# A change to a kernel

A Trainium2 kernel in Tile. Each change is traced through the code before it is run; then its result is given, and at the end why.

## The inputs

From the reference program:

~~~python
D_MODEL = 1024
BATCH = 1
SEQ = 1024
DEPTH = 2
LRU_WIDTH = D_MODEL
LRU_BLOCKS = 8
LRU_BLOCK = LRU_WIDTH // LRU_BLOCKS
CONV_WIDTH = 4
LRU_C = 8.0
HEAD_DIM = 64
N_Q_HEADS = D_MODEL // HEAD_DIM
N_KV_HEADS = 2
GQA_GROUP = N_Q_HEADS // N_KV_HEADS
ATTN_WIDTH = N_Q_HEADS * HEAD_DIM
KV_WIDTH = N_KV_HEADS * HEAD_DIM
WINDOW = 128
REL_BUCKETS = 32
REL_MAX_DIST = 128
CHUNK = 128
GMLP_WIDTH = 2 * D_MODEL
GMLP_GROUPS = 8
GMLP_GROUP_DIM = GMLP_WIDTH // GMLP_GROUPS
EPS = 1e-6
N_EVEN = (DEPTH + 1) // 2
N_ODD = DEPTH // 2
IN_A_SPLITS = (LRU_WIDTH, LRU_WIDTH, ATTN_WIDTH, KV_WIDTH, KV_WIDTH, ATTN_WIDTH)
IN_A_WIDTH = sum(IN_A_SPLITS)
OUT_A_WIDTH = LRU_WIDTH + ATTN_WIDTH
IN_C_WIDTH = 3 * GMLP_WIDTH
kernel_name = "hybrid_rglru_swa_sink_chunked_gmlp"
~~~

The reference program's inputs, by name, type and shape:

~~~text
x: float32 [1, 1024, 1024]
norm_a: float32 [1, 1024]
w_in_a: float32 [1, 1024, 4352]
conv_w: float32 [1, 4, 1024]
conv_b: float32 [1, 1024]
gate_a_w: float32 [1, 8, 128, 128]
gate_a_b: float32 [1, 1024]
gate_x_w: float32 [1, 8, 128, 128]
gate_x_b: float32 [1, 1024]
lru_lambda: float32 [1, 1024]
q_norm_g: float32 [1, 64]
k_norm_g: float32 [1, 64]
sinks: float32 [1, 16]
w_out_a: float32 [1, 2048, 1024]
rel_bias: float32 [32, 16]
norm_c: float32 [1, 1024]
w_in_c: float32 [1, 1024, 6144]
ln_v_g: float32 [1, 2048]
ln_v_b: float32 [1, 2048]
spatial_w: float32 [1, 8, 128, 128]
spatial_b: float32 [1, 8, 128]
w_out_c: float32 [1, 2048, 1024]
~~~

## The kernel

This version passes the check below. Parts that the changes do not touch are left out, as marked.

~~~python
import math
from contextlib import ExitStack
import numpy as np
import concourse.bass as bass
import concourse.tile as tile
from concourse import mybir
from concourse.masks import make_identity
from concourse._compat import with_exitstack
F32 = mybir.dt.float32
F32R = mybir.dt.float32r
AF = mybir.ActivationFunctionType
ALU = mybir.AluOpType
AX = mybir.AxisListType
ET = mybir.EngineType
P = 128
S = 1024
D = 1024
NT = S // P
KT = D // P
HD = 64
NH = 16
NKV = 2
EPS = 1e-6
SPLIT_STEPS = {2: 7, 3: 8, 4: 9, 6: 10}
NEG = -1.0e30
C_ZA, C_GA, C_Q, C_K, C_V, C_GB = 0, 1024, 2048, 3072, 3200, 3328
W_IN_A = 4352
GW = 2048
NDIST = 383
R_CONV_W, R_CONV_B, R_GAB, R_GXB, R_LAM = 0, 32, 40, 48, 56
N_ROWS = 64
def bc(ap, pos, n):
    dims = [list(d) for d in ap.ap]
    dims.insert(pos, [0, n])
    return bass.AP(tensor=ap.tensor, offset=ap.offset, ap=dims)
def flip(ap):
    dims = [list(d) for d in ap.ap]
    step, n = dims[-1]
    dims[-1] = [-step, n]
    return bass.AP(tensor=ap.tensor, offset=ap.offset + step * (n - 1), ap=dims)
def rows_bc(ap, n):
    return bass.AP(tensor=ap.tensor, offset=ap.offset, ap=[[0, P], [1, n]])
# ... lines 43 to 47 left out
):
    nc = tc.nc
    ctx.enter_context(tc.manual_schedule(engines={ET.PE}))
    w_in_a, w_out_a, w_in_c, w_out_c = w_in_a[0], w_out_a[0], w_in_c[0], w_out_c[0]
    x, out = x[0], out[0]
    const = ctx.enter_context(tc.tile_pool(name="const", bufs=1))
    big = ctx.enter_context(tc.tile_pool(name="big", bufs=16))
    wpool = ctx.enter_context(tc.tile_pool(name="wpool", bufs=5))
    rawpool = ctx.enter_context(tc.tile_pool(name="rawpool", bufs=2))
    ps = ctx.enter_context(tc.tile_pool(name="ps", bufs=8, space=bass.MemoryType.PSUM))
    dram = ctx.enter_context(tc.tile_pool(name="dram", bufs=1, space=bass.MemoryType.DRAM))
    def bank(name):
        return ps.tile([P, 512], F32, tag="p", name=name)
    def big_tile(dt, name):
        return big.tile([P, 2048], dt, tag="m", name=name)
    specs = []
    index = {}
    def add_spec(key, src):
        index[key] = len(specs)
        specs.append(src)
    def cols_k4(w, kh, c0):
        return w[kh * 512:(kh + 1) * 512, c0:c0 + 256].rearrange("(k p) c -> p k c", p=P)
    def cols_k8(w, c0):
        return w[:, c0:c0 + P].rearrange("(k p) c -> p k c", p=P)
    def cols_k2(w, r0, c0):
        return w[r0:r0 + 256, c0:c0 + 512].rearrange("(k p) c -> p k c", p=P)
# ... lines 74 to 89 left out
    def fetch_weights(i):
        for j in range(len(raws), min(i, last_spec[0]) + 1):
            raws[j] = rawpool.tile([P, specs[j].shape[1], specs[j].shape[2]], F32, tag="raw", name=f"raw{j}")
            nc.sync.dma_start(out=raws[j], in_=specs[j])
    def load_weights(i, prefetch=True):
        for j in range(len(wtiles), min(i, last_spec[0]) + 1):
            fetch_weights(j)
            hi = wpool.tile(list(raws[j].shape), F32R, tag="wh", name=f"wh{j}")
            lo = wpool.tile(list(raws[j].shape), F32R, tag="wl", name=f"wl{j}")
            nc.scalar.copy(out=hi, in_=raws[j])
            nc.vector.tensor_tensor(out=lo, in0=raws[j], in1=hi.bitcast(F32), op=ALU.subtract)
            wtiles.append((hi, lo))
            if prefetch:
                fetch_weights(j + 2)
    def weight(*key):
        i = index[key]
        load_weights(i + ahead[0])
        return wtiles[i]
    def mm3(acc, lh, ll, rh, rl, first, last, shared=False):
        nc.tensor.matmul(acc, lhsT=lh, rhs=rh, start=first, stop=False, skip_group_check=shared)
        nc.tensor.matmul(acc, lhsT=lh, rhs=rl, start=False, stop=False, skip_group_check=shared)
        nc.tensor.matmul(acc, lhsT=ll, rhs=rh, start=False, stop=last, skip_group_check=shared)
    ident = const.tile([P, P], F32, name="ident")
    make_identity(nc, ident)
    half_neg = const.tile([P, 8], F32, name="half_neg")
    nc.vector.memset(half_neg, -0.5)
    pair_ones = const.tile([P, 2], F32, name="pair_ones")
# ... lines 117 to 119 left out
    def power_rsqrt(dst, mean, width, name):
        m = small.tile([P, width], F32, tag="rsq", name=name)
        nc.vector.tensor_scalar(out=m, in0=mean[0], scalar1=mean[1], scalar2=EPS, op0=ALU.mult, op1=ALU.add)
        nc.gpsimd.tensor_tensor(out=dst, in0=m, in1=half_neg[:, :width], op=ALU.pow)
    small = ctx.enter_context(tc.tile_pool(name="small", bufs=4))
    def norm_rs(xt, t, pool):
        xs = pool.tile([P, D], F32, tag="x4k", name=f"nxs{t}", bufs=3)
        ss = small.tile([P, 1], F32, tag="nss", name=f"nss{t}")
        nc.scalar.activation(out=xs, in_=xt, func=AF.Square, accum_out=ss)
        rs = small.tile([P, 1], F32, tag="nrs", name=f"nrs{t}")
        power_rsqrt(rs, (ss, 1.0 / D), 1, f"nm{t}")
        return xs, rs
    def norm_mul(xt, xs, rs, gain, parts=1):
        n = D // parts
        for i in range(parts):
            sl = slice(i * n, (i + 1) * n)
            nc.vector.scalar_tensor_tensor(out=xs[:, sl], in0=xt[:, sl], scalar=rs, in1=gain[:, sl],
                                           op0=ALU.mult, op1=ALU.mult)
    def h_tiles(tag):
        return [[[big_tile(F32R, f"{tag}{part}{i}{j}").rearrange("p (k s) -> p k s", k=4) for j in range(2)]
                 for i in range(2)] for part in "hl"]
    def h_at(hs, k, s0, n):
        return hs[k // 4][s0 // 512][:, k % 4, s0 % 512:s0 % 512 + n]
    def norm_transpose(xs, name, hh, hl, t):
        for i in range(2):
            pt = bank(f"pt{name}_{i}")
            for k in range(4):
                nc.tensor.transpose(pt[:, k * P:(k + 1) * P], xs[:, (4 * i + k) * P:(4 * i + k + 1) * P], ident)
            src = pt.rearrange("p (k s) -> p k s", k=4)
            c0 = (t % 4) * P
            dst_h = hh[i][t // 4][:, :, c0:c0 + P]
            dst_l = hl[i][t // 4][:, :, c0:c0 + P]
            nc.scalar.copy(out=dst_h, in_=src)
            nc.vector.tensor_tensor(out=dst_l, in0=src, in1=dst_h.bitcast(F32), op=ALU.subtract)
    def proj_stationary_w(acc, key, hh, hl, s0, k0=0, k1=8):
        wh, wl = weight(*key)
        for k in range(k0, k1):
            mm3(acc, wh[:, k, :], wl[:, k, :], h_at(hh, k, s0, 512), h_at(hl, k, s0, 512),
                k == 0, k == 7)
    hh, hl = h_tiles("h")
    cols = const.tile([P, N_ROWS], F32, name="cols")
    sink_bc = const.tile([P, NH], F32, name="sink_bc")
    gk2 = const.tile([P, HD], F32, name="gk2")
    c_full = const.tile([P, 8], F32, name="c_full")
    c_half = const.tile([P, 8], F32, name="c_half")
    rdram = dram.tile([NH, 384], F32, name="rdram")
    x1dram = dram.tile([S, D], F32, name="x1dram")
    vdram = dram.tile([8, P, NT, 256], F32, name="vdram")
    ydram = dram.tile([8, P, 2, S], F32, name="ydram")
    p0 = ExitStack()
    pre = p0.enter_context(tc.tile_pool(name="pre", bufs=1, reuse_waits="tile"))
    xps = {}
    def load_x(t):
        if t % 2 == 0:
            xps[t // 2] = big_tile(F32, f"xp{t // 2}").rearrange("p (t c) -> p t c", t=2)
        xt = xps[t // 2][:, t % 2, :]
        nc.sync.dma_start(out=xt, in_=x[t * P:(t + 1) * P, :])
        return xt
    manual = tc.manual_schedule(engines={ET.Activation, ET.DVE, ET.Pool, ET.SP})
    manual.__enter__()
    xts = [load_x(0), load_x(1)]
    gain_a = pre.tile([P, D], F32, name="gain_a")
# ... lines 182 to 184 left out
    gq_bc = pre.tile([P, HD], F32, name="gq_bc")
    gk_bc = pre.tile([P, HD], F32, name="gk_bc")
# ... lines 187 to 190 left out
    v_tiles = [big_tile(F32R, f"vt{i}")[:, :1536].rearrange("p (b h c) -> p b h c", b=4, h=NKV) for i in range(2)]
    def kv_pass(t, w_part, h_part, first, last):
        if first:
            kst[t] = bank(f"pk{t}")
        hs = (hh, hl)[h_part]
        for kh in range(2):
            w = weight("kv", kh)[w_part]
            for k in range(4):
                kk = kh * 4 + k
                nc.tensor.matmul(kst[t][:, :256], lhsT=h_at(hs, kk, t * P, P), rhs=w[:, k, :],
                                 start=first and kk == 0, stop=last and kk == 7)
    def kv_raw(t):
        kraw = pre.tile([P, 256], F32, tag="kraw", name=f"kraw{t}", bufs=2)
# ... lines 204 to 207 left out
        sq = pre.tile([P, P], F32, tag="ksq", name=f"ksq{t}", bufs=2)
        nc.vector.tensor_tensor(out=sq, in0=kraw[:, :P], in1=kraw[:, :P], op=ALU.mult)
        ss = small.tile([P, 2], F32, tag="kss", name=f"kss{t}")
        nc.vector.tensor_reduce(out=ss, in_=sq.rearrange("p (h d) -> p h d", d=HD), axis=AX.X, op=ALU.add)
        rs = small.tile([P, 2], F32, tag="krs", name=f"krs{t}")
# ... lines 213 to 215 left out
    def k_norm(t):
        kraw, rs = kst[t]
        kn = pre.tile([P, 2, HD], F32, tag="kn", name=f"kn{t}", bufs=2)
        for h in range(2):
            nc.vector.scalar_tensor_tensor(out=kn[:, h, :], in0=kraw[:, h * HD:(h + 1) * HD],
                                           scalar=rs[:, h:h + 1], in1=gk2, op0=ALU.mult, op1=ALU.mult)
        ks_h = pre.tile([P, 2, 2, HD], F32R, tag="ks_h", name=f"ks_h{t}", bufs=2)
        ks_l = pre.tile([P, 2, 2, HD], F32R, tag="ks_l", name=f"ks_l{t}", bufs=2)
        nc.scalar.copy(out=ks_h, in_=bc(kn, 2, 2))
        nc.gpsimd.tensor_tensor(out=ks_l, in0=bc(kn, 2, 2), in1=ks_h.bitcast(F32), op=ALU.subtract)
        kst[t] = ks_h, ks_l
    def k_transpose(t, ks_h, ks_l):
        pt = bank(f"pkt{t}")
        for h in range(2):
            for r, ks in enumerate((ks_h, ks_l)):
                nc.tensor.transpose(pt[:, (2 * h + r) * P:(2 * h + r + 1) * P],
                                    ks[:, h].bitcast(F32).rearrange("p r d -> p (r d)"), ident)
        for h in range(2):
            nc.scalar.copy(out=kt[h][:, :, t * P:(t + 1) * P],
                           in_=pt[:, h * 256:(h + 1) * 256].rearrange("p (r s) -> p r s", r=2))
    def col(r0, n):
        return cols[:, r0 + n:r0 + n + 1]
    rel_ext = pre.tile([33, NH], F32, name="rel_ext")
    oh = pre.tile([33, NDIST + 1], F32, name="oh")
    rows = pre.tile([N_ROWS, P], F32, name="rows")
    nc.vector.memset(rel_ext, NEG)
    def load_consts():
        nc.sync.dma_start(out=sink_bc, in_=rows_bc(sinks[0], NH))
        nc.sync.dma_start(out=rel_ext[0:32, :], in_=rel_bias)
        nc.sync.dma_start(out=oh, in_=onehot)
        for r0, src in ((R_CONV_B, conv_b), (R_GAB, gate_a_b), (R_GXB, gate_x_b), (R_LAM, lru_lambda)):
            nc.sync.dma_start(out=rows[r0:r0 + 8, :], in_=src[0].rearrange("(k p) -> k p", p=P))
        nc.sync.dma_start(out=rows[R_CONV_W:R_CONV_W + 32, :],
                          in_=conv_w[0].rearrange("w (k p) -> (w k) p", p=P))
    def tail_consts():
        pb = bank("pb")
        nc.tensor.matmul(pb[:NH, :NDIST + 1], lhsT=rel_ext, rhs=oh, start=True, stop=True)
        rsb = pre.tile([NH, NDIST + 1], F32, name="rsb")
        nc.vector.tensor_copy(out=rsb, in_=pb[:NH, :NDIST + 1])
        nc.sync.dma_start(out=rdram, in_=rsb)
        pr = bank("pr")
        nc.tensor.transpose(pr[:, :N_ROWS], rows, ident[:N_ROWS, :N_ROWS])
        nc.vector.tensor_copy(out=cols, in_=pr[:, :N_ROWS])
    gb_acc = {}
    yb = [None] * 4
    def gb_step(c, f, half, khalf):
        if yb[c] is None:
            yb[c] = big_tile(F32, f"yb{c}").rearrange("p (f s) -> p f s", f=2)
        if khalf == 0:
            gb_acc[0] = bank(f"gb{c}_{f}_{half}")
        acc = gb_acc[0]
        proj_stationary_w(acc, ("gb", 2 * c + f), hh, hl, half * 512, khalf * 4, khalf * 4 + 4)
        return (yb[c][:, f, half * 512:(half + 1) * 512], acc) if khalf == 1 else None
    def gb_silu(c):
        nc.scalar.activation(out=yb[c], in_=yb[c], func=AF.Silu)
    def gb_part(c, f, half):
        for kh in range(2):
            evac = gb_step(c, f, half, kh)
        nc.scalar.copy(out=evac[0], in_=evac[1])
    def decay_consts():
        lam = cols[:, R_LAM:R_LAM + 8]
        sp = [const.tile([P, 8], F32, name=f"sp{i}") for i in range(5)]
# ... lines 278 to 295 left out
    def norm_next(t):
        if t < NT:
            xsr[t] = norm_rs(xts[t], t, pre)
    def mul_next(t):
        if t < NT:
            norm_mul(xts[t], *xsr[t], gain_a, parts=2 if t < 2 else 1)
    def transpose_next(t):
        if t < NT:
            norm_transpose(xsr[t][0], t, hh, hl, t)
# ... lines 305 to 352 left out
    at = p1.enter_context(tc.tile_pool(name="at", bufs=2, reuse_waits="tile"))
# ... lines 354 to 356 left out
    def bias_tile(hp):
        if hp not in bias_tiles:
            bt = at.tile([P, 2, 256], F32, tag="bias", name=f"bias{hp}")
            src = bass.AP(tensor=rdram.tensor, offset=rdram.offset + hp * 2 * 384,
                          ap=[[1, P], [384, 2], [1, 256]])
            nc.sync.dma_start(out=bt, in_=src)
            bias_tiles[hp] = bt
        return bias_tiles[hp]
    q_state = {}
    def q_step(hc, j):
        c, half = divmod(hc, 2)
        p, kh = divmod(j, 2)
        if kh == 0:
            q_state["acc"] = bank(f"pq{hc}_{p}")
        proj_stationary_w(q_state["acc"], ("q", c, p), hh, hl, half * 512, kh * 4, kh * 4 + 4)
        return kh == 1
    def q_parts(hc, p):
        acc = q_state["acc"]
        if p == 0:
            q_state[hc] = at.tile([P, 4, 4, P], F32R, tag="qs", name=f"qs{hc}"), []
        qs = q_state[hc][0]
        def block(p0):
            return flip(acc[p0:p0 + HD, :].rearrange("p (b s) -> p b s", b=4))
        sq = at.tile([P, 4, P], F32, tag="sq", name=f"sq{hc}_{p}", bufs=1)
# ... lines 381 to 387 left out
    def q_stats(hc, p, sq):
        acc = bank(f"st{hc}_{p}")
        for b in range(4):
            nc.tensor.matmul(acc[:, 2 * b:2 * b + 2], lhsT=sq[:, b, :], rhs=pair_ones, start=True, stop=True)
        m = small.tile([P, 8], F32, tag="qm", name=f"qm{hc}_{p}", bufs=2)
        rs = small.tile([P, 8], F32, tag="qrs", name=f"qrs{hc}_{p}", bufs=5)
        rms = small.tile([P, 8], F32, tag="qrms", name=f"qrms{hc}_{p}", bufs=5)
        nc.vector.tensor_scalar(out=m, in0=acc[:, :8], scalar1=1.0 / HD, scalar2=EPS, op0=ALU.mult, op1=ALU.add)
        nc.gpsimd.tensor_tensor(out=rs, in0=m, in1=half_neg, op=ALU.pow)
        nc.gpsimd.tensor_tensor(out=rms, in0=m, in1=rs, op=ALU.mult)
        q_state[hc][1].append((rs, rms))
    def att_bias(u):
        c, b = units[u]
        k0 = 0 if b else P
        e = at.tile([P, 4, 256], F32, tag="e", name=f"e{u}")
# ... lines 403 to 412 left out
    def att_s(u):
# ... lines 414 to 419 left out
        qs, norms = q_state[2 * c + b // 4]
        mx = small.tile([P, 4], F32, tag="mx", name=f"mx{u}")
        nm = small.tile([P, 4], F32, tag="nm", name=f"nm{u}")
        sums = small.tile([P, 4], F32, tag="sums", name=f"sums{u}")
# ... lines 424 to 440 left out
        es = small.tile([P, 4], F32, tag="es", name=f"es{u}")
        nc.vector.tensor_tensor(out=es, in0=sink_bc[:, 4 * c:4 * c + 4], in1=nm, op=ALU.add)
        st["nm"], st["sums"], st["es"] = nm, sums, es
    def att_exp(u):
        st = state[u]
        e = st["e"][:, :, st["k0"]:256]
        for h in range(4):
            nc.scalar.activation(out=e[:, h], in_=e[:, h], func=AF.Exp,
                                 bias=st["nm"][:, h:h + 1], accum_out=st["sums"][:, h:h + 1])
        nc.scalar.activation(out=st["es"], in_=st["es"], func=AF.Exp)
    def att_scale(u):
        st = state[u]
        e = st["e"][:, :, st["k0"]:256]
        den = small.tile([P, 4], F32, tag="den", name=f"den{u}")
        nc.vector.tensor_tensor(out=den, in0=st["sums"], in1=st["es"], op=ALU.add)
        nc.vector.reciprocal(out=den, in_=den)
        for h in range(4):
            nc.vector.tensor_scalar(out=e[:, h], in0=e[:, h], scalar1=den[:, h:h + 1], scalar2=None, op0=ALU.mult)
    def att_pt(u):
# ... lines 460 to 462 left out
        for half in range(0 if b else 1, 2):
# ... lines 464 to 466 left out
            ph = at.tile([P, 2, 2, P], F32R, tag=f"ph{half}", name=f"ph{u}_{half}", bufs=1)
            pl = at.tile([P, 2, 2, P], F32R, tag=f"pl{half}", name=f"pl{u}_{half}", bufs=1)
# ... lines 469 to 472 left out
    def att_pv(u):
# ... lines 474 to 487 left out
        ot = at.tile([P, 256], F32, tag="ot", name=f"ot{u}")
# ... lines 489 to 491 left out
    def att_out(u):
        c, b = units[u]
        acc, ot = state[u]["acc"], state[u]["ot"]
        nc.vector.tensor_tensor(out=ot[0:HD, :], in0=acc[0:HD, 0:256], in1=ot[0:HD, :], op=ALU.add)
        nc.vector.tensor_tensor(out=ot[HD:P, :], in0=acc[HD:P, 256:512], in1=ot[HD:P, :], op=ALU.add)
        y = yb[c][:, :, b * P:(b + 1) * P]
        nc.gpsimd.tensor_tensor(out=y, in0=flip(ot.rearrange("p (j s) -> p j s", j=2)), in1=y, op=ALU.mult)
        state[u] = None
    za0 = [None]
    mix_acc = {}
    def mix_a_part(n, kind, half, khalf):
        if khalf == 0:
            mix_acc[n, kind, half] = bank(f"{kind}{n}_{half}")
        proj_stationary_w(mix_acc[n, kind, half], (kind, n), hh, hl, half * 512, khalf * 4, khalf * 4 + 4)
    def mix_a_product(n, kind):
        for half in range(2):
            for kh in range(2):
                mix_a_part(n, kind, half, kh)
    def mix_a_first(b):
        if b == 0:
            za0[0] = big_tile(F32, "za0").rearrange("p (i s) -> p i s", i=2)
        i, half, kh = b // 4, (b // 2) % 2, b % 2
        mix_a_part(0, ("za", "ga")[i], half, kh)
        return (za0[0][:, i, half * 512:(half + 1) * 512], mix_acc[0, ("za", "ga")[i], half]) if kh else None
    NU = len(units)
    manual = tc.manual_schedule(engines={ET.Activation, ET.DVE, ET.Pool})
# ... lines 518 to 526 left out
    for t in range(NU + 2):
# ... lines 528 to 541 left out
        if 1 <= t <= NU:
            att_exp(t - 1)
        if new and c and b == 0:
            gb_silu(c)
        if new:
# ... lines 547 to 550 left out
        if 1 <= t <= NU:
            att_scale(t - 1)
        if new and b in SPLIT_STEPS:
            load_weights(SPLIT_STEPS[b] + 4 * c)
        if q_done:
# ... lines 556 to 562 left out
        if t >= 2:
            att_out(t - 2)
    manual.__exit__(None, None, None)
    p1.close()
    def load_x1(src, tiles):
        for i in range(len(tiles), len(tiles) + 2):
            xt = big_tile(F32, "x1").rearrange("p (t c) -> p t c", t=2)
            nc.sync.dma_start(out=xt, in_=src[i * 256:(i + 1) * 256, :].rearrange("(t p) c -> p t c", p=P))
            tiles.append(xt)
    def split_a(hi, lo, src):
        hi, lo = [part.rearrange("p (k s) -> p k s", k=2) for part in (hi, lo)]
        nc.scalar.copy(out=hi, in_=src)
        nc.vector.tensor_tensor(out=lo, in0=src, in1=hi.bitcast(F32), op=ALU.subtract)
        return hi, lo
    def split_b(src, name):
        hi = wpool.tile([P, 2, 512], F32R, tag="wh", name=f"wh_{name}")
        lo = wpool.tile([P, 2, 512], F32R, tag="wl", name=f"wl_{name}")
        nc.scalar.copy(out=hi, in_=src)
        nc.vector.tensor_tensor(out=lo, in0=src, in1=hi.bitcast(F32), op=ALU.subtract)
        return hi, lo
    def load_quarter(alloc, w, r0, nh):
        ts = []
        for j in range(2):
            ts.append(alloc(j))
            nc.sync.dma_start(out=ts[j], in_=cols_k2(w, r0 + 256 * j, nh * 512))
        return ts
    def raw_quarter(w, r0, nh, name):
        return load_quarter(lambda j: rawpool.tile([P, 2, 512], F32, tag="raw", name=f"{name}{j}"), w, r0, nh)
    def winograd(acc_tiles, pool_of, w, parts, b11, first_a, done, after):
        sub, add = ALU.subtract, ALU.add
        plan = [(0, False, (0, 0)), (1, False, (0, 0)), (1, False, (1, 1)), (0, True, (0, 1)), (1, True, (0, 1)),
                (0, True, (1, 1)), (0, True, (1, 0))]
        turns = [(i, n) for i in range(3) for n in range(2)] + [(i, n) for n in range(2) for i in (3, 4)] + \
            [(i, n) for i in (5, 6) for n in range(2)]
        needs = [[], ["b21"], ["b12"], ["b22"], [], ["b11"], ["b21"]]
        t = [b11[0], None]
        b = {}
        xs = {}
        loaded = [0]
        def load_b(s):
            while loaded[0] <= min(s, len(turns) - 1):
                i, n = turns[loaded[0]]
                for name in needs[i]:
                    kh, nh = int(name[1]) - 1, int(name[2]) - 1
                    b[n, name] = load_quarter(
                        lambda j: pool_of().tile([P, 2, 512], F32, tag="braw", name=f"{name}_{i}{n}_{j}", bufs=4),
                        w, parts[n][0] + kh * 512, nh)
                if (i, n) == (1, 0):
                    t[1] = load_quarter(lambda j: pool_of().tile([P, 2, 512], F32, tag="t1", name=f"b11_{j}", bufs=2),
                                        w, parts[1][0], 0)
                loaded[0] += 1
        def combine(eng, dst, p, q, op):
            for j in range(2):
                eng.tensor_tensor(out=dst[j], in0=p[j], in1=q[j], op=op)
        def quarter(n, kh, h):
            return [parts[n][1](2 * kh + j)[:, :, h * 512:(h + 1) * 512] for j in range(2)]
        def sums_a(n, i):
            a11, a21, a12, a22 = [quarter(n, kh, h) for kh in range(2) for h in range(2)]
            if i == 1:
                xs[n] = [pool_of().tile([P, 2, 512], F32, tag="x4k", name=f"sa{n}_{j}", bufs=3) for j in range(2)]
                combine(nc.vector, xs[n], a21, a22, add)
            elif i == 2:
                combine(nc.vector, a21, a11, a21, sub)
                combine(nc.vector, a11, xs[n], a11, sub)
            else:
                combine(nc.vector, a12, a12, a11, sub)
        early = {1: [(0, 1)], 2: [(0, 2)], 3: [(1, 1)], 4: [(1, 2)], 5: [(0, 4)], 7: [(1, 4)]}
        def sources(i, n):
            if i == 0:
                return quarter(n, 0, 0), b11[n]
            if i == 1:
                return quarter(n, 1, 0), b[n, "b21"]
            if i == 2:
                combine(nc.vector, t[n], b[n, "b12"], t[n], sub)
                return xs[n], t[n]
            if i == 3:
                combine(nc.vector, t[n], b[n, "b22"], t[n], sub)
                return quarter(n, 0, 0), t[n]
            if i == 4:
                return quarter(n, 1, 0), b[n, "b22"]
            if i == 5:
                combine(nc.vector, b[n, "b11"], t[n], b[n, "b11"], sub)
                return quarter(n, 0, 1), b[n, "b11"]
            combine(nc.vector, t[n], b[n, "b21"], t[n], sub)
            return quarter(n, 1, 1), t[n]
        def operands(s):
            load_b(s + 1)
            src_a, src_b = sources(*turns[s])
            pa, pb = [], []
            for j in range(2):
                if s == 0 and j == 0:
                    pa.append(first_a)
                else:
                    parts_tile = big_tile(F32R, f"wa{s}_{j}")
                    pa.append(split_a(parts_tile[:, :1024], parts_tile[:, 1024:], src_a[j]))
                pb.append(split_b(src_b[j], f"w{s}_{j}"))
            return pa, pb
        sets = {}
        manual = tc.manual_schedule(engines={ET.Pool, ET.SP})
        manual.__enter__()
        ops = operands(0)
        count = len(turns)
        for s, (i, n) in enumerate(turns):
            for args in early.get(s, []):
                sums_a(*args)
            nxt = operands(s + 1) if s + 1 < count else None
            pa, pb = ops
            bank_set, adds, (ih, nh) = plan[i]
            if not adds and n == 0:
                sets[bank_set] = [bank(f"m{s}_{m}") for m in range(4)]
            accs = sets[bank_set]
            order = [(j, m) for m in range(4) for j in range(2)] if s == count - 1 else \
                [(j, m) for j in range(2) for m in range(4)]
            for j, m in order:
                for k in range(2):
                    sl = slice(m * P, (m + 1) * P)
                    mm3(accs[m], pa[j][0][:, k, sl], pa[j][1][:, k, sl], pb[j][0][:, k, :], pb[j][1][:, k, :],
                        not adds and n == 0 and j == 0 and k == 0, n == 1 and j == 1 and k == 1, shared=True)
                if j == 1 and n == 1:
                    tok = 4 * ih + m
                    dst = acc_tiles[tok // 2][:, tok % 2, nh * 512:(nh + 1) * 512]
                    nc.vector.tensor_tensor(out=dst, in0=accs[m], in1=dst, op=add)
                    if i in (1, 4, 5, 6):
                        done(tok, nh, dst)
                after(s, j, m)
            ops = nxt
        manual.__exit__(None, None, None)
    ahead[0] = 4
    ya = [None] * 4
    p3 = ExitStack()
    ma = p3.enter_context(tc.tile_pool(name="ma", bufs=1, reuse_waits="tile"))
    def mix_a_conv(n):
        if n == 0:
            z = za0[0][:, 0, :]
        else:
            z = ma.tile([P, S], F32, tag="z", name=f"z{n}")
            for h in range(2):
                nc.scalar.copy(out=z[:, h * 512:(h + 1) * 512], in_=mix_acc[n, "za", h])
        xa = ma.tile([P, S], F32, tag="xa", name=f"xa{n}", bufs=2)
# ... lines 702 to 706 left out
    def mix_a_split(n, xa):
        xh = ma.tile([P, S], F32R, tag="xh", name=f"xh{n}")
        xl = ma.tile([P, S], F32R, tag="xl", name=f"xl{n}")
        nc.scalar.copy(out=xh, in_=xa)
        nc.vector.tensor_tensor(out=xl, in0=xa, in1=xh.bitcast(F32), op=ALU.subtract)
        return xa, xh, xl
    def mix_a_silu(n):
        sg = ma.tile([P, S], F32, tag="sg", name=f"sg{n}")
        if n % 2 == 0:
            ya[n // 2] = big_tile(F32, f"ya{n // 2}").rearrange("p (f s) -> p f s", f=2)
        y = ya[n // 2][:, n % 2, :]
        for h in range(2):
            sl = slice(h * 512, (h + 1) * 512)
            ga = mix_acc[n, "ga", h] if n else za0[0][:, 1, sl]
            nc.scalar.activation(out=sg[:, sl], in_=ga, func=AF.Sigmoid)
            nc.vector.tensor_tensor(out=y[:, sl], in0=ga, in1=sg[:, sl], op=ALU.mult)
        return y
    def mix_a_gates(n, xa, xh, xl):
        gr = ma.tile([P, 2, P], F32, tag="gr", name=f"gr{n}")
        nc.sync.dma_start(out=gr[:, 0, :], in_=gate_a_w[0, n])
        nc.sync.dma_start(out=gr[:, 1, :], in_=gate_x_w[0, n])
        gh = ma.tile([P, 2, P], F32R, tag="gh", name=f"gh{n}")
        gl = ma.tile([P, 2, P], F32R, tag="gl", name=f"gl{n}")
        nc.scalar.copy(out=gh, in_=gr)
        nc.vector.tensor_tensor(out=gl, in0=gr, in1=gh.bitcast(F32), op=ALU.subtract)
        r = ma.tile([P, S], F32, tag="r", name=f"r{n}", bufs=2)
        it = ma.tile([P, S], F32, tag="it", name=f"it{n}")
# ... lines 734 to 740 left out
    def mix_a_scan(n, r, it, xa):
        em = ma.tile([P, S], F32, tag="sg", name=f"em{n}")
        nc.scalar.activation(out=em, in_=r, func=AF.Tanh, scale=c_half[:, n:n + 1])
        nc.scalar.activation(out=r, in_=r, func=AF.Exp, scale=c_full[:, n:n + 1])
        nc.vector.scalar_tensor_tensor(out=em, in0=r, scalar=1.0, in1=em, op0=ALU.add, op1=ALU.mult)
        nc.gpsimd.tensor_tensor(out=it, in0=it, in1=xa, op=ALU.mult)
        nc.vector.scalar_tensor_tensor(out=r, in0=em, scalar=2.0, in1=em, op0=ALU.add, op1=ALU.mult)
        nc.scalar.activation(out=r, in_=r, func=AF.Sqrt, scale=-1.0)
        nc.vector.tensor_scalar(out=em, in0=em, scalar1=1.0, scalar2=None, op0=ALU.add)
        nc.vector.tensor_tensor(out=it, in0=it, in1=r, op=ALU.mult)
        nc.vector.tensor_tensor_scan(out=r, data0=em, data1=it, initial=0.0, op0=ALU.mult, op1=ALU.add)
        return r
    def mix_a_out(y, r):
        nc.gpsimd.tensor_tensor(out=y, in0=y, in1=r, op=ALU.mult)
    manual = tc.manual_schedule(engines={ET.Activation, ET.DVE})
# ... lines 756 to 788 left out
    r = mix_a_scan(7, *mix_a_gates(7, *split))
    b11 = raw_quarter(w_out_a, 1024, 0, "rawa")
    first = split_a(ma.tile([P, S], F32R, tag="xh", name="first_a0"), ma.tile([P, S], F32R, tag="xl", name="first_a1"),
                    yb[0][:, :, 0:512])
# ... lines 793 to 796 left out
    late = {"po": p4.enter_context(tc.tile_pool(name="po", bufs=1, reuse_waits="tile"))}
    h1h, h1l = [[None] * 2 for _ in range(2)], [[None] * 2 for _ in range(2)]
    st_all = const.tile([P, NT, 8, 6], F32, name="st_all")
    def v_stats(t, g, src):
        for i in range(2):
            nc.vector.bn_stats(out=st_all[:, t, g + i, :], in_=src[:, i * 256:(i + 1) * 256])
    def v_tile(t):
        acc = bank(f"v0_{t}")
        for k in range(8):
            wh, wl = weight("v", k // 2)
            mm3(acc, h_at(h1h, k, t * P, P), h_at(h1l, k, t * P, P), wh[:, k % 2, :], wl[:, k % 2, :],
                k == 0, k == 7)
        vst = late["vp"].tile([P, 1024], F32, tag="vst", name=f"vst{t}", bufs=4)[:, :512]
        nc.scalar.copy(out=vst, in_=acc)
        v_stats(t, 0, acc)
        nc.sync.dma_start(out=vdram[0:2, :, t, :].rearrange("g p c -> p g c"),
                          in_=vst.rearrange("p (g c) -> p g c", g=2))
    def x1_row(t):
        return x1[t // 2][:, t % 2, :]
    def norm_c_transpose(t):
        for hs, part in ((h1h, "h"), (h1l, "l")):
            for i in range(2):
                if hs[i][t // 4] is None:
                    hs[i][t // 4] = big_tile(F32R, f"g{part}{i}{t // 4}").rearrange("p (k s) -> p k s", k=4)
        norm_transpose(x1_row(t), f"c{t}", h1h, h1l, t)
    def x1_done(t, nh, dst):
        if nh == 1 - t // 4:
            xt = x1_row(t)
            nc.sync.dma_start(out=x1dram[t * P:(t + 1) * P, :], in_=xt)
            _, rs = norm_rs(xt, f"c{t}", late["po"])
            norm_mul(xt, xt, rs, late["gain_c"])
    def out_a_after(s, j, m):
        if s == 0 and j == 0 and m == 0:
            load_x1(x, x1)
        if s == 7 and (j, m) == (0, 0):
            late["gain_c"] = late["po"].tile([P, D], F32, tag="gain_c", name="gain_c")
            nc.sync.dma_start(out=late["gain_c"], in_=rows_bc(norm_c[0], D))
        if s == 12 and j == 1 and m in (1, 3):
            norm_c_transpose(m // 2)
        if s == 13 and j == 1 and m in (0, 1):
            norm_c_transpose(2 + m)
    b11_tile = big_tile(F32, "b11a").rearrange("p (j k s) -> p j k s", j=2, k=2)
    b11 = b11, load_quarter(lambda j: b11_tile[:, j], w_out_a, 0, 0)
    x1 = []
    load_x1(x, x1)
    winograd(x1, lambda: late["po"], w_out_a, [(1024, yb.__getitem__), (0, ya.__getitem__)], b11, first, x1_done,
             out_a_after)
    last_spec[0] = len(specs) - 1
    p4.close()
    p5 = ExitStack()
    late["vp"] = p5.enter_context(tc.tile_pool(name="vp", bufs=1, reuse_waits="tile"))
    for t in range(4):
        v_tile(t)
        norm_c_transpose(4 + t)
    (b11, b12), (b21, b22) = [[(h1h[i][j], h1l[i][j]) for j in range(2)] for i in range(2)]
    tsum = [[big_tile(F32R, f"t{i}{part}").rearrange("p (k s) -> p k s", k=4) for part in "hl"] for i in range(4)]
    whole = {}
    def token_sum(i):
        if i % 2 == 0:
            tiles = [late["vp"].tile([P, 1024], F32, tag=("vst" if i else f"vsum{j}"), name=f"t{i}w{j}",
                                     bufs=4 if i else 1) for j in range(2)]
            whole[i] = [tiles[k // 2][:, k % 2 * 512:(k % 2 + 1) * 512] for k in range(4)]
        elif i == 1:
            whole[1] = whole[3] = [late["vp"].tile([P, 512], F32, tag="sum", name=f"t1w{k}", bufs=4) for k in range(4)]
        p, q = ((b12, b11), (b22, 0), (b22, b12), (b21, 1))[i]
        for k in range(4):
            eng = nc.vector if k < 3 else nc.gpsimd
# ... lines 864 to 873 left out
    def token_sum_split(i):
        for k in range(4):
            hi, lo = [part[:, k, :] for part in tsum[i]]
            nc.scalar.copy(out=hi, in_=whole[i][k])
            nc.vector.tensor_tensor(out=lo, in0=whole[i][k], in1=hi.bitcast(F32), op=ALU.subtract)
    def v_operands(vc):
        raw = []
        for d in range(2):
            for kh in range(2):
                pool, tag = (late["vp"], f"raw{kh}") if d else (rawpool, "raw")
                raw.append(pool.tile([P, 4, 256], F32, tag=tag, name=f"rawv{vc}_{d}{kh}"))
                nc.sync.dma_start(out=raw[-1], in_=cols_k4(w_in_c, kh, GW + vc * 512 + d * 256))
        a11, a12, a21, a22 = raw
        sums, ops = [], []
        def make(i):
            if i == 2:
                sums.extend(late["vp"].tile([P, 4, 256], F32, tag=f"vsum{j}", name=f"vs{vc}_{j}") for j in range(2))
# ... lines 891 to 897 left out
            hi = wpool.tile([P, 4, 256], F32R, tag="wh", name=f"whv{vc}_{i}")
            lo = wpool.tile([P, 4, 256], F32R, tag="wl", name=f"wlv{vc}_{i}")
# ... lines 900 to 913 left out
    def run(steps):
        for f, *args in steps:
            f(*args)
    def v_chunk(vc, ops, steps):
        sets = [[bank(f"v{vc}_{j}_{i}") for i in range(2)] for j in range(3)]
        vs = [late["vp"].tile([P, 1024], F32, tag="vst", name=f"vst{vc}_{j}", bufs=4) for j in range(4)]
# ... lines 920 to 942 left out
    def group_operands(kind, g):
        c0 = (2 * GW if kind == "g" else 0) + g * 256
        raw = []
        for kh in range(2):
            raw.append(rawpool.tile([P, 4, 256], F32, tag="raw", name=f"raw{kind}{g}_{kh}"))
# ... lines 948 to 951 left out
        def add_up(i):
            sums.append(late["vp"].tile([P, 4, P], F32, tag="sum", name=f"s{i}{kind}{g}", bufs=4))
            p, q, op = ((a21, a22, ALU.add), (sums[0], a11, ALU.subtract), (a11, a21, ALU.subtract),
                        (a12, sums[1 % len(sums)], ALU.subtract))[i]
            nc.gpsimd.tensor_tensor(out=sums[i], in0=p, in1=q, op=op)
        def split(i):
            srcs = (a11, a12) if i == 0 else (a22,) if i == 3 else (sums[1], sums[0]) if i == 1 else sums[2:]
            hi = wpool.tile([P, 2, 4, P], F32R, tag="wh", name=f"wh{kind}{g}_{i}")
            lo = wpool.tile([P, 2, 4, P], F32R, tag="wl", name=f"wl{kind}{g}_{i}")
            for j, src in enumerate(srcs):
                nc.scalar.copy(out=hi[:, j], in_=src)
                nc.vector.tensor_tensor(out=lo[:, j], in0=src, in1=hi[:, j].bitcast(F32), op=ALU.subtract)
                ops.append((hi[:, j], lo[:, j]))
# ... lines 965 to 967 left out
    manual = tc.manual_schedule(engines={ET.Activation, ET.DVE, ET.Pool, ET.SP})
# ... lines 969 to 976 left out
        def load_next():
            if vc < 3:
                v_chunk_steps["next"] = v_operands(vc + 1)
            else:
                following.extend(group_operands(*order[0]))
                for i, part in {0: 2, 1: 2, 2: 3, 3: 3, 5: 5, 6: 6}.items():
                    steps.setdefault(part, []).extend(following[1].get(i, []))
        def make_next(i):
            v_chunk_steps["next"][1](i)
# ... lines 986 to 1002 left out
    gp = late["vp"] = p5.enter_context(tc.tile_pool(name="gp", bufs=1, reuse_waits="tile"))
    mv = const.tile([P, NT, 2], F32, name="mv")
    rstd = const.tile([P, NT], F32, name="rstd")
# ... lines 1006 to 1008 left out
    def group_prep(g):
        v = big_tile(F32, f"vg{g}").rearrange("p (t c) -> p t c", t=NT)
        nc.sync.dma_start(out=v, in_=vdram[g])
        lng = gp.tile([P, 256], F32, tag="lng", name=f"lng{g}")
        lnb = gp.tile([P, 256], F32, tag="lnb", name=f"lnb{g}")
        sb = gp.tile([P, P], F32, tag="sb", name=f"sb{g}", bufs=2)
        nc.sync.dma_start(out=lng, in_=rows_bc(ln_v_g[0, g * 256:(g + 1) * 256], 256))
        nc.sync.dma_start(out=lnb, in_=rows_bc(ln_v_b[0, g * 256:(g + 1) * 256], 256))
        nc.sync.dma_start(out=sb, in_=rows_bc(spatial_b[0, g], P))
        ws = gp.tile([P, P], F32, tag="ws", name=f"ws{g}")
        nc.sync.dma_start(out=ws, in_=spatial_w[0, g])
        return v, lng, lnb, sb, ws
    def group_mask(ws):
        nc.gpsimd.affine_select(out=ws, in_=ws, pattern=[[-1, P]], compare_op=ALU.is_ge, fill=0.0, base=0,
                                channel_multiplier=1)
    def group_ws(g, ws):
        pt = bank(f"pw{g}")
        nc.tensor.transpose(pt[:, :P], ws, ident)
        w2 = gp.tile([P, 2, P], F32R, tag="w2", name=f"w2{g}")
        nc.scalar.copy(out=w2[:, 0, :], in_=pt[:, :P])
        nc.vector.tensor_tensor(out=w2[:, 1, :], in0=pt[:, :P], in1=w2[:, 0, :].bitcast(F32), op=ALU.subtract)
        return w2.rearrange("p r t -> p (r t)")
    def group_norm(t, v, lng, lnb, vh, vl, eng):
        vv = v[:, t, :]
        nc.vector.scalar_tensor_tensor(out=vv, in0=vv, scalar=mv[:, t, 0:1], in1=lng,
                                       op0=ALU.subtract, op1=ALU.mult)
        nc.vector.scalar_tensor_tensor(out=vv, in0=vv, scalar=rstd[:, t:t + 1], in1=lnb,
                                       op0=ALU.mult, op1=ALU.add)
        nc.scalar.copy(out=vh[:, t, :], in_=vv)
        for i in [t - 1] * (t > 0) + [t] * (t == NT - 1):
            eng.tensor_tensor(out=vl[:, i, :], in0=v[:, i, :], in1=vh[:, i, :].bitcast(F32), op=ALU.subtract)
    def group_product(kind, g, ops, done, steps):
        accs = [bank(f"{kind}{g}_{i}") for i in range(3)]
        for i, (j, adds, bop) in enumerate(plan):
            acc = accs[j]
            (ah, al), (bh, bl) = ops[i], bops[bop]
            for k in range(4):
                mm3(acc, ah[:, k, :], al[:, k, :], bh[:, k, :], bl[:, k, :], not adds and k == 0, k == 3, shared=True)
            done(i, acc)
            run(steps.get(i, []))
    def group_gate(g, ops, steps):
        sg = big_tile(F32, f"sg{g}").rearrange("p (d h s) -> p d h s", d=2, h=2)
        c11, c12, c21, c22 = [sg[:, d, h, :] for d in range(2) for h in range(2)]
        def done(i, acc):
            if i in (0, 2, 3):
                nc.scalar.copy(out={0: c11, 2: c12, 3: c22}[i], in_=acc)
            elif i == 6:
                nc.scalar.activation(out=c21, in_=acc, func=AF.Silu)
            else:
                c = {1: c11, 4: c22, 5: c12}[i]
                nc.vector.tensor_tensor(out=c, in0=acc, in1=c, op=ALU.add)
                nc.scalar.activation(out=c, in_=c, func=AF.Silu)
        group_product("g", g, ops, done, steps)
        return sg
    def group_u(g, ops, sg, steps):
        us = [gp.tile([P, 512], F32, tag="ug", name=f"ug{g}_{i}", bufs=4) for i in range(4)]
        c11, c12, c21, c22 = us
        gates = [sg[:, d, h, :] for d in range(2) for h in range(2)]
        def done(i, acc):
            if i in (0, 2, 3):
                nc.scalar.copy(out={0: c11, 2: c12, 3: c22}[i], in_=acc)
            elif i == 6:
                nc.vector.tensor_tensor(out=c21, in0=acc, in1=gates[2], op=ALU.mult)
            else:
                j = {1: 0, 4: 3, 5: 1}[i]
                nc.vector.tensor_tensor(out=us[j], in0=acc, in1=us[j], op=ALU.add)
                nc.gpsimd.tensor_tensor(out=us[j], in0=us[j], in1=gates[j], op=ALU.mult)
        group_product("u", g, ops, done, steps)
        return us
    def group_spatial(g, d, half, ug, vhl, w2, sb):
        vh, vl = vhl
        y = gp.tile([P, 4, P], F32, tag="yt", name=f"yt{g}_{d}_{half}", bufs=2)
        avs, yys = [], []
        for i in range(2):
# ... lines 1083 to 1088 left out
            avs.append(acc.rearrange("p (c r t) -> p r c t", c=2, r=2))
            yys.append(y[:, 2 * i:2 * i + 2, :])
        for av, yy in zip(avs, yys):
            nc.vector.tensor_tensor(out=yy, in0=av[:, 0], in1=bc(sb, 1, 2), op=ALU.add)
# ... lines 1093 to 1095 left out
        nc.sync.dma_start(out=ydram[g, :, d, half * 512:(half + 1) * 512], in_=ug)
    yg = {}
    def load_y(g):
        yg[g] = big_tile(F32, f"yg{g}").rearrange("p (f s) -> p f s", f=2)
        nc.sync.dma_start(out=yg[g], in_=ydram[g])
    spatial = []
    for n, (kind, g) in enumerate(order):
        nxt, steps = following
        if kind == "g":
            v, lng, lnb, sb, ws = group_prep(g)
            w2 = []
            for i, args in enumerate(spatial):
                steps.setdefault(i, []).insert(i > 0, (group_spatial, *args))
            steps.setdefault(4, []).append((group_mask, ws))
            steps[5].append((lambda: w2.append(group_ws(g, ws)),))
            sg = group_gate(g, ops, steps)
        else:
            vh = gp.tile([P, NT, 256], F32R, tag="vh", name=f"vh{g}")
            vl = gp.tile([P, NT, 256], F32R, tag="vl", name=f"vl{g}")
            for i in range(8):
                steps.setdefault(i // 2 if g == 7 else min(i, 6), []).append(
                    (group_norm, i, v, lng, lnb, vh, vl, nc.gpsimd if g == 7 else nc.vector))
            us = group_u(g, ops, sg, steps)
            spatial = [(g, d, half, us[2 * d + half], (vh, vl), w2[0], sb)
                       for d, half in ((0, 0), (0, 1), (1, 1), (1, 0))]
        ops = nxt
        following = group_operands(*order[n + 2]) if n + 2 < len(order) else (None, {})
    load_y(0)
    for args in spatial:
        group_spatial(*args)
    manual.__exit__(None, None, None)
    b11 = raw_quarter(w_out_c, 0, 0, "rawc")
    load_y(1)
    first_tile = big_tile(F32R, "first_c")
    first = split_a(first_tile[:, :1024], first_tile[:, 1024:], yg[0][:, :, 0:512])
    b11_tile = big_tile(F32, "b11c").rearrange("p (j k s) -> p j k s", j=2, k=2)
    b11 = b11, load_quarter(lambda j: b11_tile[:, j], w_out_c, 1024, 0)
    for g in (4, 5):
        load_y(g)
    p5.close()
    sp = ctx.enter_context(tc.tile_pool(name="sp", bufs=1, reuse_waits="tile"))
    for g in (2, 3):
        load_y(g)
    x2 = []
    load_x1(x1dram, x2)
    def store(t, n, dst):
        nc.sync.dma_start(out=out[t * P:(t + 1) * P, n * 512:(n + 1) * 512], in_=dst)
    def out_c_after(s, j, m):
        if s < 2 and j == 0 and m == 0:
            load_y(6 + s)
        if s == 2 and j == 0 and m == 0:
            load_x1(x1dram, x2)
    winograd(x2, lambda: sp, w_out_c, [(0, yg.__getitem__), (1024, lambda g: yg[4 + g])], b11, first, store, out_c_after)
def distance_onehot():
    max_exact, buckets, max_dist, window = 16, 32, 128, 128
    oh = np.zeros((33, NDIST + 1), np.float32)
    for i in range(NDIST + 1):
        dist = 255 - i
        if 0 <= dist < window:
            if dist < max_exact:
                b = dist
            else:
                b = min(max_exact + int(math.log(dist / max_exact) / math.log(max_dist / max_exact)
                                        * (buckets - max_exact)), buckets - 1)
        else:
            b = buckets
        oh[b, i] = 1.0
    return oh
_INS = ['x', 'norm_a', 'w_in_a', 'conv_w', 'conv_b', 'gate_a_w', 'gate_a_b', 'gate_x_w', 'gate_x_b',
        'lru_lambda', 'q_norm_g', 'k_norm_g', 'sinks', 'w_out_a', 'rel_bias', 'norm_c', 'w_in_c', 'ln_v_g',
        'ln_v_b', 'spatial_w', 'spatial_b', 'w_out_c']
_OUTS = [((1, 1024, 1024), 'float32')]
def kernel(**inputs):
# ... lines 1169 to 1173 left out
    nc = _bacc.Bacc("TRN2", target_bir_lowering=False, num_devices=1, dynamic_dma_scratch_size=1024)
    arrays, args = {}, []
    given = {name: _np.ascontiguousarray(inputs[name]) for name in _INS}
    given["onehot"] = distance_onehot()
    for name, a in given.items():
        arrays[f"in_{name}_dram"] = a
        args.append(nc.dram_tensor(f"in_{name}_dram", a.shape, _mybir.dt.from_np(a.dtype), kind="ExternalInput").ap())
    for i, (shape, dtype) in enumerate(_OUTS):
        dt = _mybir.dt.from_np(_np.dtype(dtype))
        args.append(nc.dram_tensor(f"out_{i}_dram", shape, dt, kind="ExternalOutput").ap())
    with _tile.TileContext(nc, schedule_with_timeline_sim=True) as tc:
        trunk_kernel(tc, *args)
    r = _run(nc, [arrays], core_ids=[0])
    got = tuple(r.results[0][f"out_{i}_dram"] for i in range(len(_OUTS)))
    return got[0]
~~~

## The check

Each version is built for the chip and then run in the instruction-level simulator with its race detector on. The run must end, and the outputs must be finite and agree with the reference within bounds. A version can fail by a data race, a semaphore race, a deadlock, NaN or inf, wrong values, a read of memory that it has not written, or a refusal by the build. The simulator fills memory that was never written with NaN and refuses most reads of bytes that still belong to an earlier tile. Tile gives a tile its slot at its first write; tiles of one tag take their slots in the order in which the code first writes them, while other ready work may be reordered; a deadlock over slots is found when the kernel is built. The race detector takes semaphore waits and drains, with what follows from them, as order. Queue order serves between TensorE's matmuls and transposes, except in the row-tile case below; on another engine it does not order a compute instruction's write after an earlier compute instruction's read, whatever the distance. It also counts as data races, when nothing orders them, two engines on one PSUM bank and 32-partition quadrant, reads included; two matmuls from different row tiles of one tiling mode into one bank and quadrant; and two Pool instructions in which different Q7 cores both read or both write the same 16 partitions, the cores being counted from each operand's start partition. A wait on an engine's compute instruction covers its earlier compute instructions. Most reads of SBUF or PSUM bytes last written under another tensor's name are refused, padding included.

## Change 1, to the kernel above

~~~diff
--- before.py
+++ after.py
@@ -122,13 +122,18 @@
         nc.vector.tensor_scalar(out=m, in0=mean[0], scalar1=mean[1], scalar2=EPS, op0=ALU.mult, op1=ALU.add)
         nc.gpsimd.tensor_tensor(out=dst, in0=m, in1=half_neg[:, :width], op=ALU.pow)
     small = ctx.enter_context(tc.tile_pool(name="small", bufs=4))
-    def norm_rs(xt, t, pool):
+    def norm_square(xt, t, pool):
         xs = pool.tile([P, D], F32, tag="x4k", name=f"nxs{t}", bufs=3)
         ss = small.tile([P, 1], F32, tag="nss", name=f"nss{t}")
         nc.scalar.activation(out=xs, in_=xt, func=AF.Square, accum_out=ss)
+        return xs, ss
+    def norm_root(ss, t):
         rs = small.tile([P, 1], F32, tag="nrs", name=f"nrs{t}")
         power_rsqrt(rs, (ss, 1.0 / D), 1, f"nm{t}")
-        return xs, rs
+        return rs
+    def norm_rs(xt, t, pool):
+        xs, ss = norm_square(xt, t, pool)
+        return xs, norm_root(ss, t)
     def norm_mul(xt, xs, rs, gain, parts=1):
         n = D // parts
         for i in range(parts):
@@ -588,7 +593,7 @@
         return ts
     def raw_quarter(w, r0, nh, name):
         return load_quarter(lambda j: rawpool.tile([P, 2, 512], F32, tag="raw", name=f"{name}{j}"), w, r0, nh)
-    def winograd(acc_tiles, pool_of, w, parts, b11, first_a, done, after):
+    def winograd(acc_tiles, pool_of, w, parts, b11, first_a, done, after, finish):
         sub, add = ALU.subtract, ALU.add
         plan = [(0, False, (0, 0)), (1, False, (0, 0)), (1, False, (1, 1)), (0, True, (0, 1)), (1, True, (0, 1)),
                 (0, True, (1, 1)), (0, True, (1, 0))]
@@ -629,27 +634,25 @@
         early = {1: [(0, 1)], 2: [(0, 2)], 3: [(1, 1)], 4: [(1, 2)], 5: [(0, 4)], 7: [(1, 4)]}
         def sources(i, n):
             if i == 0:
-                return quarter(n, 0, 0), b11[n]
+                return quarter(n, 0, 0), b11[n], None
             if i == 1:
-                return quarter(n, 1, 0), b[n, "b21"]
+                return quarter(n, 1, 0), b[n, "b21"], None
             if i == 2:
-                combine(nc.vector, t[n], b[n, "b12"], t[n], sub)
-                return xs[n], t[n]
+                return xs[n], t[n], (b[n, "b12"], t[n])
             if i == 3:
-                combine(nc.vector, t[n], b[n, "b22"], t[n], sub)
-                return quarter(n, 0, 0), t[n]
+                return quarter(n, 0, 0), t[n], (b[n, "b22"], t[n])
             if i == 4:
-                return quarter(n, 1, 0), b[n, "b22"]
+                return quarter(n, 1, 0), b[n, "b22"], None
             if i == 5:
-                combine(nc.vector, b[n, "b11"], t[n], b[n, "b11"], sub)
-                return quarter(n, 0, 1), b[n, "b11"]
-            combine(nc.vector, t[n], b[n, "b21"], t[n], sub)
-            return quarter(n, 1, 1), t[n]
+                return quarter(n, 0, 1), b[n, "b11"], (t[n], b[n, "b11"])
+            return quarter(n, 1, 1), t[n], (b[n, "b21"], t[n])
         def operands(s):
             load_b(s + 1)
-            src_a, src_b = sources(*turns[s])
+            src_a, src_b, of = sources(*turns[s])
             pa, pb = [], []
             for j in range(2):
+                if of:
+                    nc.vector.tensor_tensor(out=src_b[j], in0=of[0][j], in1=of[1][j], op=sub)
                 if s == 0 and j == 0:
                     pa.append(first_a)
                 else:
@@ -658,14 +661,14 @@
                 pb.append(split_b(src_b[j], f"w{s}_{j}"))
             return pa, pb
         sets = {}
-        manual = tc.manual_schedule(engines={ET.Pool, ET.SP})
+        manual = tc.manual_schedule(engines={ET.Activation, ET.DVE, ET.Pool, ET.SP})
         manual.__enter__()
         ops = operands(0)
         count = len(turns)
         for s, (i, n) in enumerate(turns):
+            nxt = operands(s + 1) if s + 1 < count else None
             for args in early.get(s, []):
                 sums_a(*args)
-            nxt = operands(s + 1) if s + 1 < count else None
             pa, pb = ops
             bank_set, adds, (ih, nh) = plan[i]
             if not adds and n == 0:
@@ -686,6 +689,7 @@
                         done(tok, nh, dst)
                 after(s, j, m)
             ops = nxt
+        finish()
         manual.__exit__(None, None, None)
     ahead[0] = 4
     ya = [None] * 4
@@ -823,9 +827,18 @@
         if nh == 1 - t // 4:
             xt = x1_row(t)
             nc.sync.dma_start(out=x1dram[t * P:(t + 1) * P, :], in_=xt)
-            _, rs = norm_rs(xt, f"c{t}", late["po"])
-            norm_mul(xt, xt, rs, late["gain_c"])
+            ss = norm_square(xt, f"c{t}", late["po"])[1]
+            rs = []
+            norms.append([0, lambda: rs.append(norm_root(ss, f"c{t}")),
+                          lambda: norm_mul(xt, xt, rs[0], late["gain_c"])])
+    norms = []
+    def norms_step(least):
+        for one in norms:
+            one[0] += 1
+            if one[0] > least and len(one) > 1:
+                one.pop(1)()
     def out_a_after(s, j, m):
+        norms_step(1)
         if s == 0 and j == 0 and m == 0:
             load_x1(x, x1)
         if s == 7 and (j, m) == (0, 0):
@@ -840,7 +853,7 @@
     x1 = []
     load_x1(x, x1)
     winograd(x1, lambda: late["po"], w_out_a, [(1024, yb.__getitem__), (0, ya.__getitem__)], b11, first, x1_done,
-             out_a_after)
+             out_a_after, lambda: [norms_step(0) for _ in range(2)])
     last_spec[0] = len(specs) - 1
     p4.close()
     p5 = ExitStack()
@@ -1145,7 +1158,8 @@
             load_y(6 + s)
         if s == 2 and j == 0 and m == 0:
             load_x1(x1dram, x2)
-    winograd(x2, lambda: sp, w_out_c, [(0, yg.__getitem__), (1024, lambda g: yg[4 + g])], b11, first, store, out_c_after)
+    winograd(x2, lambda: sp, w_out_c, [(0, yg.__getitem__), (1024, lambda g: yg[4 + g])], b11, first, store, out_c_after,
+             lambda: None)
 def distance_onehot():
     max_exact, buckets, max_dist, window = 16, 32, 128, 128
     oh = np.zeros((33, NDIST + 1), np.float32)
~~~

### Trace

1. Hunks in order.
 - `norm_rs` is split into `norm_square` (tags `x4k`, `nss`) and `norm_root` (tags `nrs`, `rsq`).
 - `winograd` gains the parameter `finish`.
 - `sources` returns a third item, the combine operands. `operands` does that combine per `j` on VectorE.
 - The manual schedule in `winograd` adds Activation and DVE.
 - `operands(s + 1)` moves ahead of the `early` sums.
 - `finish()` runs before the manual schedule ends.
 - `x1_done` appends root and multiply to `norms`, and `norms_step(1)` runs in `out_a_after`.
 - Both `winograd` calls pass a `finish`.

2. `norm_rs` for the first phase. It still emits Square with `accum_out=ss`, then the `nrs` tile, the VectorE scale and the Pool `pow`. The sequence matches the old one, so `norm_next` sees no change.

3. The combine operands.
 - For i=2 the old line was `combine(nc.vector, t[n], b[n, "b12"], t[n], sub)`. The new one gives `src_b = t[n]`, `of = (b12, t[n])`, so out = b12 - t.
 - For i=5, out is `b11`, computed as t - b11 as before.
 - i=3 and i=6 give b22 - t and b21 - t, also as before.
 - The combine for `j` precedes `split_b(src_b[j])` in the same trip, and halves j=0 and j=1 are distinct tiles. All operands are SBUF fp32 of shape [128, 2, 512]. The values are the same.

4. Does moving `operands(s + 1)` ahead of `sums_a` make an operand read old or missing data? Turns by index: 0 (0,0), 1 (0,1), 2 (1,0), 3 (1,1), 4 (2,0), 5 (2,1), 6 (3,0), 7 (4,0), 8 (3,1), 9 (4,1), 10 (5,0), 11 (5,1), 12 (6,0), 13 (6,1).
 - Trip 1: `operands(2)` reads a12 of n=0, then sums (0,1) make `xs[0]`, first read by `operands(4)` in trip 3.
 - Trip 2: `operands(3)` reads a12 of n=1; sums (0,2) write a21 and a11 of n=0. The changed a11 is needed by `operands(6)` in trip 5.
 - Trip 3: `operands(4)` reads `xs[0]`; sums (1,1) make `xs[1]` for `operands(5)` in trip 4.
 - Trip 4: `operands(5)` reads `xs[1]`; sums (1,2) then change n=1's a11, needed by `operands(8)` in trip 7.
 - Trip 5: `operands(6)` reads a11 of n=0; sums (0,4) change a12, needed in trip 6.
 - Trip 7: `operands(8)` reads a11 of n=1; sums (1,4) change a12 for `operands(9)` in trip 8.

 Every needed sum is at least one trip ahead, and no swapped pair touches the same tile with a write.

5. With ACT and DVE now in code order, can a slot wait point at later work on the same engine? Tag `x4k` has 3 slots. `xs[0]` takes two in trip 1, and `xs[1]`'s first tile takes the third in trip 3. Its second tile needs `xs[0]`'s first tile back. The last readers are sums (0,2) in trip 2 and `operands(4)`, which now stands before `sums_a(1, 1)`. Under the old order this in-order queue would have blocked itself; the move closes that.

6. Tag `braw`, 4 slots, two tiles a load.
 - b12 of n=0 is loaded in `operands(3)` over b21 of n=0, read in `operands(2)`.
 - b22 of n=0 loads in `operands(5)` over b12 of n=0, read by the combine in `operands(4)`.
 - b11 of n=0 loads in `operands(9)` over b22 of n=0, last read in `operands(7)`.
 - b11 of n=1 loads in `operands(10)` over b22 of n=1, last read in `operands(9)`.
 - b21 of n=0 loads in `operands(11)` over b11, read in `operands(10)`; the last b21 loads in `operands(12)` over b11 of n=1, read in `operands(11)`.

 All point backwards.

7. Tag `m`, 16 slots, during out_a. `yb` 4, `ya` 4, `b11a` 1, `x1` 2, wa0_1, wa1_0 and wa1_1 make 14; the second `load_x1` makes 16. `b11a` frees after `operands(1)`, leaving four rotating slots for `wa`. wa2 takes b11a's slot and wa0_1's, and wa3 waits on turn 1. So `operands(s + 1)` waits only on PE turn s-1 or before. For `wh`/`wl` with 5 slots, tiles 2s+2 and 2s+3 wait on tiles 2s-3 and 2s-2, from turns s-2 and s-1. No cycle forms.

8. Out_c: six `yg`, `first_c`, `b11c`, two `x2` and three `wa` make 13; yg6 is 14, wa2 fills 16. yg7 takes a slot freed by turn 0 or by `b11c`, then wa3 the others. The second x2 pair in trip 2 takes wa1's slots after turn 1. Later trips hold 8 + 4 + 4 = 16. `operands(3)` reads yg6 and yg7, loaded in trips 0 and 1.

9. PSUM: m0, m2, then m4 over m2's banks. m2 is evacuated by VectorE adds in trip 3, which queue after `operands(4)`; that waits only on PE turn 2 and earlier. Set 1 ends at s=9, leaving four banks for the transposes in trips 12 and 13.

10. Do the delayed norms finish before their readers? `x1_done` takes toks 0–3 at s=9 (i=4, nh=1) and toks 4–7 at s=13 (i=6, nh=0). Tok0: appended at (j,m)=(1,0), where `norms_step(1)` counts 1; root at (1,1); multiply at (1,2). Tok3: appended at (1,3), root at s=10 (0,0), multiply at (0,1). The transposes of rows 0–3 start at s=12, later. At s=13, order is m outer: tok4 root at m=1 j=0, multiply at m=1 j=1; tok6 multiplies at m=3 j=1; tok7 counts 1. `finish` steps with least 0 twice: root, then multiply. `norm_c_transpose(4 + t)` comes after `winograd` returns.

11. Closures: `xt`, `ss`, `rs`, `t` belong to each `x1_done` call, so late binding does no harm, and `rs[0]` exists because root pops first. At most two `nss` tiles are live among 4 slots. `gain_c` is loaded at s=7, before the first multiply. The `nxs` tile has no reader, so its slot comes back after Square; `xs` tiles ended in trip 4. The multiply overwrites `xt` after the store to `x1dram`, and Tile's tracking makes it wait for that DMA.

12. Big slots for `h1h`/`h1l`: the first four are written at s=12 after `operands(13)`, emitted at the head of trip 12, made the last reads of `ya`; `yb` ended in trip 11. Eight slots are free by then.

13. Engine pairs: Square on ScalarE feeds VectorE, then Pool, then VectorE, all through tracked tiles. The Trainium skill's VectorE page warns that DRAIN does not make a same-engine read-after-write safe; Tile emits those waits for the in-place combines. Lines 793–796 are left out, and nothing above rests on them.

14. Weighing: no fault was met. The riskiest new access is the write of `xs[1]`'s second tile over `xs[0]`'s slot on an in-order VectorE, closed by `nxt = operands(s + 1)` now standing before `sums_a(*args)`. The forecast is a pass.

Verdict before the run: it passes the check (chance of passing: 90 in 100).

### Result

The version passed the check. It also gave the right result on a Trainium2 chip.

## Why change 1 passed

A near version deadlocked:

~~~text
DeadlockException: Deadlock detected!
Tile raw34_6705 (needed by I-6706, InstDMACopy from kernel.py::93) is waiting for a slot of tag 'raw' of pool 'rawpool' (bufs=2); all of that tag's slots are held by rawa0_5498, rawa1_5500.
Tile b22_30_0_5893 (needed by I-5894, InstDMACopy from kernel.py::592) is waiting for a slot of tag 'braw' of pool 'po' (bufs=4); all of that tag's slots are held by b12_20_0_5743, b12_20_1_5745, b12_21_0_5817, b12_21_1_5819.
Tile sa1_1_5762 (needed by I-5764, InstTensorTensor from kernel.py::621) is waiting for a slot of tag 'x4k' of pool 'po' (bufs=3); all of that tag's slots are held by sa0_0_5609, sa0_1_5610, sa1_0_5761.
[cut]
~~~

From that version to this one:

~~~diff
--- before.py
+++ after.py
@@ -668,5 +668,5 @@
         for s, (i, n) in enumerate(turns):
             nxt = operands(s + 1) if s + 1 < count else None
-            for args in early.get(s + 1, []):
+            for args in early.get(s, []):
                 sums_a(*args)
             pa, pb = ops
~~~

The tight place is tag `x4k` with `bufs=3`, where two pairs of sums need four tiles. `sums_a(1, 1)` writes `xs[1]`, and its second tile must take a slot of `xs[0]`. That slot returns only after its last readers: `combine(nc.vector, a11, xs[n], a11, sub)` in trip 2 and the `split_a` of `operands(4)`, whose subtract is on VectorE.

With `ET.DVE` in the manual schedule, an add waiting for the slot holds back every later VectorE instruction. The readers must therefore stand earlier in the code. `nxt = operands(s + 1)` followed by `early.get(s, [])` does this: trip 3 emits `operands(4)` first, then `sums_a(1, 1)`.

The near version used `early.get(s + 1, [])`, which puts `sums_a(1, 1)` in trip 2 after `operands(3)`, one trip before `operands(4)`. The message shows that state: `sa1_1_5762` waits, with the slots held by `sa0_0_5609`, `sa0_1_5610` and `sa1_0_5761`. The `braw` wait is likely a consequence: `b22_30_0_5893` needs a slot of `b12_20`, read in `operands(4)`. The `raw34_6705` wait is likely one too, since `rawa0` and `rawa1` are `t[0]`, used until `operands(12)`.

The slot rule comes from the code and the message. The chip result is reported separately from the simulator pass.

The trace in hindsight. The forecast was right. Step 5 decided it: it counted three `x4k` slots against four tiles, named the last readers, and found that `operands(4)` stands before `sums_a(1, 1)`. The near version's message shows the same tag blocked once that order is lost.

One detail is false: step 4 says that `xs[0]` is first read by `operands(4)` in trip 3, but sums (0,2) already read it in trip 2, as step 5 says. The conclusion stands, since `xs[0]` is made in trip 1. Otherwise the recount agrees: `braw` reuse always points to an earlier `operands` call, `wa` tiles wait on turn s-1 or before, and the norms of rows 0 to 3 end by s=10, ahead of the transposes at s=12.

The result settles the `big`, `braw` and PSUM slot doubts of steps 6 to 9 and 12 for this build. Step 13 noted left-out lines and rested nothing on them.

To carry over. When a change puts VectorE in code order, check for each tag that the last readers of the tile whose slot is reused are emitted before the write that needs the slot, counting tiles against `bufs`, as with four `x4k` tiles in three slots.
